# Final RMS norm and output store: squares, scaling and stores redistributed between ScalarE and VectorE

A Trainium2 kernel in raw Bass, reviewed for correctness before it was run.

## The reference

~~~python
import jax, jax.numpy as jnp
from jax import lax
import numpy as np
D_MODEL = 1024
BATCH = 1
SEQ = 256
DEPTH = 1
CONV_WIDTH = D_MODEL
CONV_K = 3
RWKV_HEAD = 64
RWKV_HEADS = D_MODEL // RWKV_HEAD
RWKV_WIDTH = RWKV_HEADS * RWKV_HEAD
DECAY_LORA = 64
AAA_LORA = 64
GATE_LORA = 160
N_EXPERTS = 32
TOP_K = 4
D_FF = D_MODEL
SWIGLU_ALPHA = 1.702
SWIGLU_LIMIT = 7.0
MOE_BLOCK = 256
NORM_EPS = 1e-5
GN_EPS = 64e-5
CONV_COLS = 3 * CONV_WIDTH
RWKV_COLS = 3 * RWKV_WIDTH + DECAY_LORA + AAA_LORA + GATE_LORA
GATE_COLS = 2 * D_MODEL
PROJ_COLS = CONV_COLS + RWKV_COLS + GATE_COLS
kernel_name = "hybrid_conv_rwkv7_moe_block"
def rmsnorm(x, g):
    xf = x.astype(jnp.float32)
    y = xf * lax.rsqrt(jnp.mean(xf * xf, axis=-1, keepdims=True) + NORM_EPS)
    return (y * g.astype(jnp.float32)).astype(x.dtype)
def short_conv_mixer(p, conv_w):
    gb, gc, xin = jnp.split(p, 3, axis=-1)
    u = gc * xin
    s = u.shape[1]
    up = jnp.pad(u, ((0, 0), (CONV_K - 1, 0), (0, 0)))
    conv = sum(conv_w[j] * up[:, j:j + s] for j in range(CONV_K))
    return gb * conv
def rwkv7_time_mix(p, mu, w0, w2, a0, a2, g2, k_k, k_a, r_k, ln_g, ln_b):
    f32 = jnp.float32
    bsz, s, _ = p.shape
    p = p.astype(f32)
    p_prev = jnp.pad(p, ((0, 0), (1, 0), (0, 0)))[:, :-1]
    p = p + (p_prev - p) * mu
    r, k, v, wd, ad, gd = jnp.split(
        p, [RWKV_WIDTH, 2 * RWKV_WIDTH, 3 * RWKV_WIDTH,
            3 * RWKV_WIDTH + DECAY_LORA, 3 * RWKV_WIDTH + DECAY_LORA + AAA_LORA], axis=-1)
    w = -jax.nn.softplus(-(w0 + jnp.tanh(wd) @ w2)) - 0.5
    decay = jnp.exp(-jnp.exp(w))
    a = jax.nn.sigmoid(a0 + ad @ a2)
    g = jax.nn.sigmoid(gd) @ g2
    heads = lambda t: t.reshape(bsz, s, RWKV_HEADS, RWKV_HEAD)
    kk = heads(k * k_k)
    kk = kk / jnp.maximum(jnp.sqrt(jnp.sum(kk * kk, axis=-1, keepdims=True)), 1e-12)
    k = k * (1.0 + (a - 1.0) * k_a)
    r_h, k_h, v_h, w_h, a_h = heads(r), heads(k), heads(v), heads(decay), heads(a)
    def step(state, inp):
        r_t, w_t, k_t, v_t, kk_t, a_t = inp
        sa = jnp.einsum('bhij,bhj->bhi', state, kk_t)
        state = (state * w_t[:, :, None, :]
                 + jnp.einsum('bhi,bhj->bhij', -sa, kk_t * a_t)
                 + jnp.einsum('bhi,bhj->bhij', v_t, k_t))
        return state, jnp.einsum('bhij,bhj->bhi', state, r_t)
    xs = tuple(jnp.moveaxis(t, 1, 0) for t in (r_h, w_h, k_h, v_h, kk, a_h))
    s0 = jnp.zeros((bsz, RWKV_HEADS, RWKV_HEAD, RWKV_HEAD), f32)
    _, y = lax.scan(step, s0, xs)
    y = jnp.moveaxis(y, 0, 1)
    mean = jnp.mean(y, axis=-1, keepdims=True)
    var = jnp.mean(jnp.square(y - mean), axis=-1, keepdims=True)
    y = ((y - mean) * lax.rsqrt(var + GN_EPS)).reshape(bsz, s, RWKV_WIDTH) * ln_g + ln_b
    bonus = (jnp.sum(r_h * k_h * r_k, axis=-1, keepdims=True) * v_h).reshape(bsz, s, RWKV_WIDTH)
    return (y + bonus) * g
def clamped_swiglu(u):
    glu, lin = jnp.split(u, 2, axis=-1)
    glu = jnp.minimum(glu, SWIGLU_LIMIT)
    lin = jnp.clip(lin, -SWIGLU_LIMIT, SWIGLU_LIMIT)
    return glu * jax.nn.sigmoid(SWIGLU_ALPHA * glu) * (lin + 1.0)
def moe_ffn(h, router_w, router_b, w1, b1, w2, b2):
    t, d = h.shape
    logits = (h @ router_w + router_b).astype(jnp.float32)
    top_val, top_idx = lax.top_k(logits, TOP_K)
    gates = jax.nn.softmax(top_val, axis=-1).astype(h.dtype)
    n_assign = t * TOP_K
    flat_e = top_idx.reshape(-1)
    order = jnp.argsort(flat_e)
    sorted_e = flat_e[order]
    counts = jnp.bincount(flat_e, length=N_EXPERTS).astype(jnp.int32)
    padded = (counts + MOE_BLOCK - 1) // MOE_BLOCK * MOE_BLOCK
    start = jnp.cumsum(counts) - counts
    padded_end = jnp.cumsum(padded)
    padded_start = padded_end - padded
    slot_sorted = (padded_start[sorted_e] + jnp.arange(n_assign, dtype=jnp.int32) - start[sorted_e]).astype(jnp.int32)
    slot = jnp.zeros((n_assign,), jnp.int32).at[order].set(slot_sorted)
    n_blocks = -(-n_assign // MOE_BLOCK) + N_EXPERTS
    n_slots = n_blocks * MOE_BLOCK
    slot_token = jnp.full((n_slots,), t, jnp.int32).at[slot].set(
        jnp.arange(n_assign, dtype=jnp.int32) // TOP_K)
    block_expert = jnp.minimum(
        jnp.searchsorted(padded_end, jnp.arange(n_blocks, dtype=jnp.int32) * MOE_BLOCK, side='right'),
        N_EXPERTS - 1)
    h_pad = jnp.concatenate([h, jnp.zeros((1, d), h.dtype)], axis=0)
    xb = h_pad[slot_token].reshape(n_blocks, MOE_BLOCK, d)
    def expert_block(args):
        xblk, e = args
        u = xblk @ w1[e] + b1[e]
        return clamped_swiglu(u) @ w2[e] + b2[e]
    yb = lax.map(expert_block, (xb, block_expert)).reshape(n_slots, d)
    return jnp.einsum('tkd,tk->td', yb[slot].reshape(t, TOP_K, d), gates)
def setup_inputs(seed: int = 0) -> dict:
    key = jax.random.key(seed)
    ks = jax.random.split(key, 24)
    L = DEPTH
    nrm = lambda k, shape, scale: jax.random.normal(k, shape, jnp.float32) * scale
    return {
        "x": nrm(ks[0], (BATCH, SEQ, D_MODEL), 1.0),
        "norm_mix_g": 1.0 + nrm(ks[1], (L, D_MODEL), 0.02),
        "w_in": nrm(ks[2], (L, D_MODEL, PROJ_COLS), D_MODEL ** -0.5),
        "conv_w": nrm(ks[3], (L, CONV_K, CONV_WIDTH), CONV_K ** -0.5),
        "shift_mu": jax.random.uniform(ks[4], (L, RWKV_COLS), jnp.float32),
        "decay_w0": jax.random.uniform(ks[5], (L, RWKV_WIDTH), jnp.float32, minval=-6.0, maxval=-1.0),
        "decay_w2": nrm(ks[6], (L, DECAY_LORA, RWKV_WIDTH), 0.1 * DECAY_LORA ** -0.5),
        "iclr_a0": nrm(ks[7], (L, RWKV_WIDTH), 0.5),
        "iclr_a2": nrm(ks[8], (L, AAA_LORA, RWKV_WIDTH), 0.1 * AAA_LORA ** -0.5),
        "gate_g2": nrm(ks[9], (L, GATE_LORA, RWKV_WIDTH), GATE_LORA ** -0.5),
        "k_k": 0.85 + nrm(ks[10], (L, RWKV_WIDTH), 0.02),
        "k_a": 1.0 + nrm(ks[11], (L, RWKV_WIDTH), 0.02),
        "r_k": nrm(ks[12], (L, RWKV_HEADS, RWKV_HEAD), 0.1),
        "ln_x_g": 1.0 + nrm(ks[13], (L, RWKV_WIDTH), 0.02),
        "ln_x_b": nrm(ks[14], (L, RWKV_WIDTH), 0.01),
        "w_out": nrm(ks[15], (L, D_MODEL, D_MODEL), D_MODEL ** -0.5),
        "norm_ffn_g": 1.0 + nrm(ks[16], (L, D_MODEL), 0.02),
        "router_w": nrm(ks[17], (L, D_MODEL, N_EXPERTS), D_MODEL ** -0.5),
        "router_b": nrm(ks[18], (L, N_EXPERTS), 0.01),
        "exp_w1": nrm(ks[19], (L, N_EXPERTS, D_MODEL, 2 * D_FF), D_MODEL ** -0.5),
        "exp_b1": nrm(ks[20], (L, N_EXPERTS, 2 * D_FF), 0.01),
        "exp_w2": nrm(ks[21], (L, N_EXPERTS, D_FF, D_MODEL), D_FF ** -0.5),
        "exp_b2": nrm(ks[22], (L, N_EXPERTS, D_MODEL), 0.01),
        "norm_final_g": 1.0 + nrm(ks[23], (D_MODEL,), 0.02),
    }
def reference(x, norm_mix_g, w_in, conv_w, shift_mu, decay_w0, decay_w2, iclr_a0, iclr_a2,
              gate_g2, k_k, k_a, r_k, ln_x_g, ln_x_b, w_out, norm_ffn_g, router_w, router_b,
              exp_w1, exp_b1, exp_w2, exp_b2, norm_final_g):
    bsz, s, d = x.shape
    h = x
    for l in range(DEPTH):
        xn = rmsnorm(h, norm_mix_g[l])
        p = xn @ w_in[l]
        p_conv, p_rwkv, p_gate = jnp.split(p, [CONV_COLS, CONV_COLS + RWKV_COLS], axis=-1)
        y_conv = short_conv_mixer(p_conv, conv_w[l])
        y_rwkv = rwkv7_time_mix(p_rwkv, shift_mu[l], decay_w0[l], decay_w2[l], iclr_a0[l],
                                iclr_a2[l], gate_g2[l], k_k[l], k_a[l], r_k[l],
                                ln_x_g[l], ln_x_b[l]).astype(h.dtype)
        gate_conv, gate_rwkv = jnp.split(jax.nn.sigmoid(p_gate), 2, axis=-1)
        h = h + (gate_conv * y_conv + gate_rwkv * y_rwkv) @ w_out[l]
        hn = rmsnorm(h, norm_ffn_g[l]).reshape(bsz * s, d)
        h = h + moe_ffn(hn, router_w[l], router_b[l], exp_w1[l], exp_b1[l],
                        exp_w2[l], exp_b2[l]).reshape(bsz, s, d)
    return rmsnorm(h, norm_final_g)
_drawn_inputs = setup_inputs
def setup_inputs(seed=0):
    import zlib
    import numpy as np
    out = dict(_drawn_inputs(seed))
    spreads = {}
    factors = {'decay_w2': 8.0,
     'k_k': 3.589,
     'k_a': 4.402,
     'ln_x_g': 3.316,
     'ln_x_b': 5.148,
     'exp_b1': 8.0,
     'exp_b2': 8.0,
     'norm_final_g': 2.9}
    for name, (base, spread) in spreads.items():
        noise = np.random.default_rng([zlib.crc32(name.encode()), seed]).standard_normal(out[name].shape)
        drawn = base * np.exp(spread * noise) if base else spread * noise
        out[name] = __import__('jax').numpy.asarray(drawn.astype(out[name].dtype))
    for name, factor in factors.items():
        out[name] = (out[name] * factor).astype(out[name].dtype)
    return out
~~~

## The kernel before

This version passed the check below.

Parts that the change does not touch are left out, as marked.

~~~python
from contextlib import ExitStack
import numpy as np
import concourse.bass as bass
from concourse import mybir
ALU = mybir.AluOpType
ACT = mybir.ActivationFunctionType
F32 = mybir.dt.float32
BF16 = mybir.dt.bfloat16
I32 = mybir.dt.int32
U32 = mybir.dt.uint32
AX_X = mybir.AxisListType.X
P = 128
T = 256
D = 1024
TT = T // P
KT = D // P
HEAD = 64
E = 32
TOP = 4
CAP = 64
NORM_EPS, GN_EPS = 1e-5, 64e-5
ALPHA, LIMIT = 1.702, 7.0
KAPPA = float(np.exp(-0.5))
FAR = 1.0e4
COL_GB, COL_GC, COL_XIN = 0, D, 2 * D
COL_R, COL_K, COL_V = 3 * D, 4 * D, 5 * D
COL_LORA = 6 * D
LORA = 288
COL_GATE_CONV = COL_LORA + LORA
COL_GATE_RWKV = COL_GATE_CONV + D
CHUNK = 512
NCH = T // HEAD
CONSTS = [("ident", P), ("above", P), ("head_ones", P), ("ones", P), ("slot", P), ("expert", E),
# ... lines 34 to 40 left out
NCONST = _n
PARAMS = [("norm_mix_g", 8), ("mu_r", 8), ("mu_k", 8), ("mu_v", 8), ("mu_lora", 3), ("w0", 8), ("a0", 8),
# ... lines 43 to 47 left out
NPAR = _n
# ... lines 49 to 64 left out
def build(nc, x, w_in, w_out, norm_ffn_g, norm_final_g, w2, a2, g2, router_w, router_b,
          exp_w1, exp_b1, exp_w2, exp_b2, params, consts, out):
    with ExitStack() as ctx:
        def sb(name, shape, dt=F32):
            return ctx.enter_context(nc.sbuf_tensor(name, shape, dt))
        def sem(name):
            return ctx.enter_context(nc.semaphore(name))
# ... lines 72 to 77 left out
        XN, CS, SW, XI, TMP, BON, G = (arr(flat(i)) for i in (i_XN, i_CS, i_SW, i_XI, i_TMP, i_BON, i_G))
        Y = SW
        N_KEPT = NCONST - 144 - 2 * P
# ... lines 81 to 98 left out
        C = lambda n, w=P: cst[:, C_AT[n]:C_AT[n] + w]
        pc = lambda n, m, h=P: par[0:h, P_AT[n] + m:P_AT[n] + m + 1]
        sums = [ctx.enter_context(nc.psum_tensor(f"sums{t}", [P, D], F32)) for t in range(TT)]
        ps = [sums[i // 2][:, 512 * (i % 2):512 * (i % 2) + 512] for i in range(4)]
        ps += [ctx.enter_context(nc.psum_tensor(f"ps{i}", [P, 512], F32)) for i in range(4, 8)]
        UNIT = KT * HEAD
# ... lines 105 to 113 left out
        HG = (flat(i_CS)[:, 0:1024], flat(i_CS)[:, 1024:2048])
# ... lines 115 to 179 left out
        s_opened = sem("s_opened")
        s_kept = sem("s_kept")
        z_done = sem("z_done")
        z_taken = sem("z_taken")
        u_made = sem("u_made")
        u_taken = sem("u_taken")
        y_made = sem("y_made")
        s_made = sem("s_made")
        s_taken = sem("s_taken")
        wout_done = sem("wout_done")
        xt_done = sem("xt_done")
        rows_added = sem("rows_added")
        rows_turned = sem("rows_turned")
        rows_rooted = sem("rows_rooted")
        half_squares = sem("half_squares")
        bias_made = sem("bias_made")
        hn_made = sem("hn_made")
        hn_weighted = sem("hn_weighted")
        inv_made = sem("inv_made")
        routed = sem("routed")
        ranked = sem("ranked")
        gaps_made = sem("gaps_made")
        gates_made = sem("gates_made")
        rounds_in = sem("rounds_in")
        b2_in = sem("b2_in")
        b1_split = sem("b1_split")
        b2_split = sem("b2_split")
        b2_used = sem("b2_used")
        oh_ready = sem("oh_ready")
        gsel_ready = sem("gsel_ready")
        outs_zeroed = sem("outs_zeroed")
        outs_seeded = sem("outs_seeded")
        half_scaled = sem("half_scaled")
        rows_summed = sem("rows_summed")
        sel1f_ready = sem("sel1f_ready")
        rw_ready = sem("rw_ready")
        gffn_in = sem("gffn_in")
        bf_consts = sem("bf_consts")
        hnt_dve = sem("hnt_dve")
        hnt_act = sem("hnt_act")
        sel_ready = sem("sel_ready")
        gathered = sem("gathered")
        gate_turned = sem("gate_turned")
        xe_ready = sem("xe_ready")
        mask_made = sem("mask_made")
        gt_ready = sem("gt_ready")
        w1_used = sem("w1_used")
        w2_used = sem("w2_used")
        u_free = sem("u_free")
        glu_ready = sem("glu_ready")
        sig_ready = sem("sig_ready")
        act_ready = sem("act_ready")
        act_turned = sem("act_turned")
        at_ready = sem("at_ready")
        y_ready = sem("y_ready")
        combined = sem("combined")
        out_ready = sem("out_ready")
        out_done = sem("out_done")
        lin_ready = sem("lin_ready")
        round_ready = sem("round_ready")
        stream = [((COL_LORA, LORA),)]
        for c0 in (COL_K, COL_R, COL_V, COL_GATE_RWKV):
            stream += [((c0, CHUNK),), ((c0 + CHUNK, CHUNK),)]
        for m in range(0, KT, 2):
            for pair in ((COL_GC, COL_XIN), (COL_GB, COL_GATE_CONV)):
                stream += [tuple((c0 + m * P, 2 * P) for c0 in pair)]
        NIN = len(stream)
        LOADS = [0, 1, 2, 0, 1, 2, 0] + [1, 0] * 5 + [2, 1]
# ... lines 248 to 266 left out
        N_SHIFT, N_FIRST = 27, 19
# ... lines 268 to 276 left out
        BANK_A, BANK_B = (2, 4, 6, 2), (3, 5, 7, 3)
        Z, U, S_, Y_, TURN_Y = 4, 5, 6, 7, (2, 3, 2, 3)
        MERGE_AT = ((0, 1, 1), (0, 0, 0), (0, 1, 1), (0, 1, 0))
# ... lines 280 to 285 left out
        TURNS = (E - 4) // 4
        PARTS = {"e0": ((0, 4), (4, 4), (8, 2), (10, 2)),
# ... lines 288 to 296 left out
        SIDE = {4: side[:], 5: flat(i_SW)}
        AT = {"e0": 8, 0: 14, 1: 10, 2: 6, 3: 2, "w1_30": 14, "w1_31": 6, "w2_30": 6, "w2_31": 10}
# ... lines 299 to 308 left out
        HEADS, TURN, TAIL = ("e0", "e1"), (0, 1, 2, 3), ("w1_30", "w1_31", "w2_30", "w2_31")
# ... lines 310 to 322 left out
        HB = flat(i_XN).rearrange("p (t d) -> p t d", t=TT)
        HN = flat(i_CS).rearrange("p (t d) -> p t d", t=TT)
        XR = HN
        HNT = arr(flat(i_XI))
# ... lines 327 to 364 left out
        def _(sp):
# ... lines 366 to 459 left out
            load_side(1, 4)
            sp.wait_ge(blk_done, len(blocks))
            load_rows(0, "e0", 8, 2)
            sp.wait_ge(wout_done, 2 * TT - 1)
            load_rows(1, "e1", 0, 2)
            sp.wait_ge(wout_done, 2 * TT)
            load_rows(0, "e0", 10, 2)
            load_side(1, 5)
            load_second(1, 1)
            for u in range(4):
                load_expert(2 + u, 2 + u, u, u == 0)
            with sp.Fori(1, TURNS) as i:
                for u in range(4):
                    load_expert(i * 4 + (2 + u), i * 4 + (2 + u), u)
            load_last(0)
            sp.wait_ge(rounds_in, 1)
            n_rounds = sp.value_load(rounds[0:1, 0:1], min_val=1, max_val=4)
            with sp.If(n_rounds > 1):
                with sp.Fori(1, n_rounds) as r:
                    sp.wait_ge(w2_used, r * (4 * E))
                    for k, n in PARTS["e0"]:
                        load_rows(0, "e0", k, n)
                    for k, n in PARTS["e1"][:2]:
                        load_rows(1, "e1", k, n)
                    for k in SIDE:
                        load_side(1, k)
                    load_second(1, r * E + 1)
                    with sp.Fori(0, TURNS) as i:
                        for u in range(4):
                            load_expert(i * 4 + (2 + u), r * E + i * 4 + (2 + u), u)
                    load_last(r * E)
            with sp.Else():
                sp.nop()
            for t in range(TT):
                sp.wait_ge(out_ready, t + 1)
                sp.dma_start(out[0, t * P:(t + 1) * P, :], HB[:, t, :]).then_inc(out_done, 16)
            sp.wait_ge(out_done, 16 * TT)
        @block.tensor
        def _(pe):
            mm = nc.tensor.matmul
            def turned(j):
                return ps[j][:, 0:T] if j < 7 else ps[6][:, T:2 * T]
            pe.wait_ge(ident_in, 16)
            for t in range(TT):
                pe.wait_ge(x_in[t], 16)
                for k in range(KT):
                    last = nc.tensor.transpose(turned(k)[:, t * P:(t + 1) * P],
                                               flat(i_G2)[:, t * D + k * P:t * D + (k + 1) * P], C("ident"))
                    if t == 1:
                        last.then_inc(xt_done, 1)
            pe.wait_ge(ones_made, 1)
            for t in range(TT):
                pe.wait_ge(dve_rms, t + 2)
                last = mm(ps[7][:, t * P:(t + 1) * P], ones_row, scale_diag[:, t * P:(t + 1) * P], start=True, stop=True)
            last.then_inc(norm_spread, 1)
            def bank_free(b):
                if b < 4:
                    pe.wait_ge(xt_weighted, b + 1)
                elif b < N_FIRST:
                    pe.wait_ge(blk_shifted, b - 3)
                else:
                    kind, m = kinds[b - 2]
                    if kind == "shifted":
                        pe.wait_ge(blk_shifted, b - 1)
                    elif kind == "xin":
                        pe.wait_ge(x_mixed, m + 1)
                    elif kind == "gb":
                        pe.wait_ge(gb_mixed, m + 1)
                    else:
                        pe.wait_ge(blk_copied, copies(kind, m))
# ... lines 530 to 845 left out
            OUT = ((4, 5), (0, 1))
# ... lines 847 to 939 left out
            last.then_inc(gathered, 1)
            def first_rows(kind, k0, k1, r, i=None):
                for k in range(k0, k1):
                    side_row = kind == "e1" and k in SIDE
# ... lines 944 to 953 left out
                    last.then_inc(w1_used, 1)
            def second_rows(kind, k0, k1, r, i=None, bank=7, turned_act=actT):
                for row in range(k0, k1):
                    if any(row == a for a, _ in PARTS[kind]):
# ... lines 958 to 988 left out
            def between(it, first=False):
# ... lines 990 to 996 left out
                second_bias(it)
            def expert(kind, it, r, i=None):
                pe.wait_ge(xe_ready, it + 1)
                first_rows(kind, 0, 8, r, i)
# ... lines 1001 to 1039 left out
        def _(act):
# ... lines 1041 to 1045 left out
            for t in range(TT):
                act.wait_ge(x_in[t], 16)
                af(flat(i_SW)[:, 0:D], flat(i_G2)[:, t * D:(t + 1) * D], ACT.Square,
                   accum_out=col[:, t:t + 1]).then_inc(act_rms, 1)
                act.wait_ge(act_rms, t + 1)
            act.wait_ge(dve_rms, 1)
            af(col[:, 4:6], col[:, 2:4], ACT.Sqrt).then_inc(act_rms, 1)
            act.wait_ge(par_in, 16)
            for k in range(KT):
                act.wait_ge(xt_done, k + 1 if k < 6 else KT)
                src = ps[k][:, 0:T] if k < 7 else ps[6][:, T:2 * T]
                af(XN[:, k, :], src, ACT.Copy, scale=pc("norm_mix_g", k)).then_inc(xt_weighted, 1)
            act.wait_ge(dve_rms, 4)
            def take_lora(i, dst, bias=None):
                act.wait_ge(lora_done, i + 1)
                o, src = dst[:, i // 2 % KT if i < 2 * KT else i % KT, :], ps[4 + i % 4][:, 0:T]
                if bias is None:
                    af(o, src, ACT.Copy).then_inc(lora_copied, 1)
                else:
                    af(o, src, ACT.Sigmoid, bias=bias).then_inc(lora_copied, 1)
            def scaled(b):
                h = P if b == 2 else blocks[b][2]
                act.wait_ge(blk_done, b + 1)
                af(shifted(b), bank_of(b)[0:h, 0:T], ACT.Copy, scale=inv[0:h, b:b + 1]).then_inc(blk_scaled, 1)
            act.dma_start(rw, router_w[0].rearrange("(k p) e -> p k e", p=P)).then_inc(late_in, 16)
            act.dma_start(rb, router_b[0:1, :].partition_broadcast(P)).then_inc(late_in, 16)
            act.dma_start(gcol[:], norm_ffn_g[0].rearrange("(k p) -> p k", p=P),
                          allow_slow_non_contiguous=True).then_inc(late_in, 16)
            def take_key(m):
                act.wait_ge(blk_shifted, 4 + m)
                af(KK[:, m, :], Kt[:, m, :], ACT.Copy, scale=pc("k_k", m))
                af(TMP[:, m, :], Kt[:, m, :], ACT.Square, scale=pc("k_k", m)).then_inc(key_made, 1)
            def key_factor(m):
                act.wait_ge(lora_copied, 2 * m + 2)
                af(G[:, m, :], AA[:, m, :], ACT.Identity, scale=pc("k_a", m), bias=inv[:, 27 + m:28 + m]).then_inc(factor_made, 1)
            for b in range(N_FIRST):
                if b in (17, 18):
# ... lines 1083 to 1101 left out
                if b == 13:
                    act.wait_ge(dve_step, 1)
                    af(flat(i_SW), flat(i_SW), ACT.Exp, scale=-KAPPA).then_inc(act_step, 1)
                if b == 14:
                    af(flat(i_TMP), flat(i_CS), ACT.Exp, scale=-KAPPA).then_inc(act_step, 1)
                    act.wait_ge(act_step, 2)
                    af(flat(i_CS), flat(i_CS), ACT.Exp, scale=KAPPA).then_inc(act_step, 1)
                    af(dec[:], dec[:], ACT.Exp, scale=-KAPPA).then_inc(act_step, 1)
            def gate_factor(m):
                b = block_of("gate_rwkv", m)
# ... lines 1112 to 1115 left out
            def take_gc(m):
# ... lines 1117 to 1119 left out
                act.wait_ge(blk_done, b + 1)
                af(u_mix, bank_of(b)[:, 0:T], ACT.Copy).then_inc(blk_copied, 1)
            def gate_conv(m):
                b = block_of("gate_conv", m)
# ... lines 1124 to 1126 left out
            def take_bonus(i):
                act.wait_ge(pe_sum, 2)
                af(flat(i_BON)[:, 512 * i:512 * i + 512], ps[4 + i][:, :], ACT.Copy).then_inc(hs_copied, 1)
            toks = lambda c: slice(HEAD * c, HEAD * c + HEAD)
            by_m = lambda t: t.rearrange("p (m n) -> p m n", m=KT)
            def lower(c):
                act.wait_ge(dve_e[c], 2)
                af(mL[c], ps[BANK_B[c]][:, :], ACT.Copy).then_inc(act_e[c], 1)
            def square(c):
                act.wait_ge(pe_e[c], 3)
                af(mA2[c], ps[BANK_A[c]][:, :], ACT.Copy).then_inc(act_e[c], 1)
            def turn_e(c, lv):
                act.wait_ge(pe_e[c], 7 + 3 * lv)
                af(mPT[c], ps[BANK_A[c]][:, :], ACT.Copy).then_inc(act_e[c], 1)
            def turned(c, i, dst):
                act.wait_ge(pe_f[c], 4 + i)
                af(dst[:, :, toks(c)], by_m(ps[BANK_B[c]][:, :]), ACT.Copy).then_inc(act_f[c], 1)
            def take_z(c):
                act.wait_ge(z_done, c + 1)
                af(zb, ps[Z][:, :], ACT.Copy).then_inc(z_taken, 1)
            def take_u(c):
                if c:
                    act.wait_ge(y_made, c)
                act.wait_ge(u_made, c + 1)
                af(ub, ps[U][:, :], ACT.Copy).then_inc(u_taken, 1)
            def square_y(c):
                if c:
                    act.wait_ge(y_var, c)
                act.wait_ge(y_made, c + 1)
                af(sq, ps[Y_][:, :], ACT.Square).then_inc(y_squared, 1)
            def root_y(c):
                act.wait_ge(y_var, c + 1)
                af(gn[:, c % 2, 2, :], gn[:, c % 2, 1, :], ACT.Sqrt, scale=1.0 / HEAD,
                   bias=col[:, 31:32]).then_inc(y_root, 1)
            scaled(19 + 0)
            take_bonus(0)
# ... lines 1163 to 1249 left out
            GC_rows = flat(i_GC).rearrange("p (t d) -> p t d", t=TT)
            def part(s_, t):
                if s_ == 0:
                    act.wait_ge(hn_made, t + 1)
                else:
                    act.wait_ge(h3_left, 2 * t + s_)
                af(H3[:, t, s_, :], HN[:, t, :] if s_ == 0 else h3tmp[t], ACT.Copy).then_inc(h3_cast, 1)
            def take_hb(t, half):
                act.wait_ge(rows_turned, 2 * t + half + 1)
                af(HNT[:, 4 * half:4 * half + 4, t * P:(t + 1) * P],
                   ps[(2, 6)[t] + half][:, :].rearrange("p (k n) -> p k n", k=4), ACT.Copy).then_inc(hnt_act, 1)
            def square_half(half):
                act.wait_ge(rows_added, 3 + half)
                af(flat(i_GC)[:, 1536:2048], HB[:, 1, 512 * half:512 * half + 512], ACT.Square,
                   accum_out=col[:, 32 + half:33 + half]).then_inc(half_squares, 1)
            act.wait_ge(b2_split, 6)
            act.wait_ge(rows_added, 2)
            af(HN[:, 0, :], HB[:, 0, :], ACT.Square, accum_out=col[:, 8:9]).then_inc(act_chain, 1)
            act.wait_ge(act_chain, 1)
            af(col[:, 12:13], col[:, 8:9], ACT.Sqrt, scale=1.0 / D, bias=col[:, 30:31]).then_inc(rows_rooted, 1)
            take_hb(0, 1)
            part(0, 0)
# ... lines 1272 to 1275 left out
            square_half(1)
            act.wait_ge(half_squares, 2)
            act.wait_ge(bias_made, 1)
            af(col[:, 13:14], col[:, 33:34], ACT.Sqrt, scale=1.0 / D, bias=col[:, 34:35]).then_inc(rows_rooted, 1)
            act.wait_ge(hn_weighted, 2)
            act.wait_ge(inv_made, 1)
            af(HN[:, 1, :], HN[:, 1, :], ACT.Copy, scale=col[:, 15:16]).then_inc(hn_made, 1)
            part(0, 1)
            act.wait_ge(gaps_made, 1)
            af(ge[:, :, 0:TOP], ge[:, :, 0:TOP], ACT.Exp).then_inc(gates_made, 1)
            act.wait_ge(gathered, 1)
            af(xe, ps[6][:, :], ACT.Copy).then_inc(xe_ready, 1)
            part(1, 1)
            part(2, 1)
            act.wait_ge(h3_cast, 6)
            act.dma_start(gfin, norm_final_g.partition_broadcast(P)).then_inc(gfin_in, 16)
            act.wait_ge(rounds_in, 1)
            n_rounds = act.value_load(rounds[0:1, 0:1], min_val=1, max_val=4)
            with act.Fori(0, n_rounds) as r:
                def swiglu_gate(it):
                    act.wait_ge(glu_ready, it + 1)
                    af(sig, glu, ACT.Sigmoid, scale=ALPHA).then_inc(sig_ready, 1)
                def take_rows(it):
                    act.wait_ge(gathered, it + 1)
                    af(xe, ps[6][:, :], ACT.Copy).then_inc(xe_ready, 1)
                def take_act(it, dst=actT):
                    act.wait_ge(act_turned, it + 1)
                    af(dst, ps[4][:, :], ACT.Copy).then_inc(at_ready, 1)
                with act.Fori(0, E - 1) as e:
                    swiglu_gate(r * E + e)
                    take_rows(r * E + e + 1)
                    take_act(r * E + e)
                swiglu_gate(r * E + (E - 1))
                take_rows(r * E + E)
                take_act(r * E + (E - 1), last_actT)
            af(gn[:, 0, 0, 0:1], col[:, 31:32], ACT.Sqrt)
            def square_half(t, half):
                act.wait_ge(last_sum, n_rounds * 2 + t)
                if not half:
                    act.wait_ge(half_scaled, 2 * t + 1)
                af(GC_rows[:, t, 512 * half:512 * half + 512], ps[2 * t + half], ACT.Square,
                   accum_out=col[:, 32 + 2 * t + half:33 + 2 * t + half]).then_inc(half_squares, 1)
            def root_rows(t):
                act.wait_ge(rows_summed, t + 1)
                af(col[:, 20 + t:21 + t], col[:, 36 + t:37 + t], ACT.Sqrt, scale=1.0 / D, bias=col[:, 30:31]).then_inc(rows_rooted, 1)
            square_half(0, 1)
            square_half(0, 0)
            square_half(1, 1)
            root_rows(0)
            square_half(1, 0)
            root_rows(1)
        @block.gpsimd
        def _(pool):
            nb = 3 * E
            ptt, pcp = nc.gpsimd.tensor_tensor, nc.gpsimd.tensor_copy
            by_m = lambda t: t.rearrange("p (m n) -> p m n", m=KT)
            def first_e(c):
                pool.wait_ge(dve_e[c], 1)
                ptt(by_m(mE[c]), by_m(mAT[c]), C("ident64", 64).unsqueeze(1).to_broadcast([P, KT, HEAD]),
                    ALU.add).then_inc(e1_made[c], 1)
            per_feature = lambda name: par[:, P_AT[name]:P_AT[name] + KT].unsqueeze(2).to_broadcast([P, KT, T])
            nc.gpsimd.memset(ones_row, 1.0).then_inc(ones_made, 1)
            pool.wait_ge(xt_done, KT)
            pool.wait_ge(act_rms, 2)
            pool.wait_ge(const_rest, 32)
            pool.wait_ge(b1_in, 48)
            pcp(b1s[0:nb, :], b1f[0:nb, :]).then_inc(b1_split, 1)
            pool.wait_ge(b1_split, 1)
            ptt(b1f[0:nb, :], b1f[0:nb, :], b1s[0:nb, :], ALU.subtract).then_inc(b1_split, 1)
            pool.wait_ge(b1_split, 2)
            pcp(b1m, b1f[0:nb, :]).then_inc(b1_split, 1)
            pool.wait_ge(b1_split, 3)
            pcp(b1s[E:2 * E, :], b1m[E:2 * E, :]).then_inc(b1_split, 1)
            pool.wait_ge(b1_split, 4)
            ptt(b1f[2 * E:nb, :], b1f[2 * E:nb, :], b1m[2 * E:nb, :], ALU.subtract).then_inc(b1_split, 1)
            pool.wait_ge(b1_split, 5)
            pcp(b1s[2 * E:nb, :], b1f[2 * E:nb, :]).then_inc(b1_split, 1)
            pool.wait_ge(b1_split, 6)
            pool.sem_inc(b1_split, 1)
            pool.wait_ge(b2_in, 48)
            nc.gpsimd.tensor_copy(b2s, b2f).then_inc(b2_split, 1)
            pool.wait_ge(b2_split, 1)
            nc.gpsimd.tensor_tensor(b2f, b2f, b2s, ALU.subtract).then_inc(b2_split, 1)
            pool.wait_ge(b2_split, 2)
            nc.gpsimd.tensor_copy(b2m, b2f).then_inc(b2_split, 1)
# ... lines 1361 to 1372 left out
            pool.wait_ge(dve_step, 6)
            ptt(BON, BON, per_feature("ln_b"), ALU.add).then_inc(factors_ready, 1)
            pool.wait_ge(factors_ready, 1)
            pool.wait_ge(scr_used, KT)
# ... lines 1377 to 1384 left out
            nc.gpsimd.memset(zeros, 0.0).then_inc(bf_consts, 1)
            def left(t, s_):
                pool.wait_ge(h3_cast, 3 * t + s_ + 1)
                ptt(h3tmp[t], HN[:, t, :] if s_ == 0 else h3tmp[t], H3[:, t, s_, :], ALU.subtract).then_inc(h3_left, 1)
            left(0, 0)
            left(0, 1)
# ... lines 1391 to 1394 left out
        def _(v):
# ... lines 1396 to 1403 left out
            def root_mean(src, dst, signal):
                ts(col[:, dst:dst + 2], col[:, src:src + 2], 1.0 / D, NORM_EPS, ALU.mult, ALU.add).then_inc(signal, 1)
            nc.vector.memset(col[:, 30:31], NORM_EPS)
            link(nc.vector.memset(col[:, 31:32], GN_EPS))
# ... lines 1408 to 1412 left out
            for t in range(TT):
                ts(scale_diag[:, t * P:(t + 1) * P], C("ident"), col[:, 6 + t:7 + t], None, ALU.mult).then_inc(dve_rms, 1)
            v.wait_ge(norm_spread, 1)
            for k in range(KT):
# ... lines 1417 to 1425 left out
            def shift(b):
# ... lines 1427 to 1429 left out
                o = shifted(b)
                stt(o[:, 1:T], bank_of(b)[0:h, 0:T - 1], mu, o[:, 1:T], ALU.mult, ALU.add).then_inc(blk_shifted, 1)
            def bonus(m):
                v.wait_ge(blk_shifted, 12 + m)
                stt(BON[:, m, :], R[:, m, :], pc("r_k", m), Kt[:, m, :], ALU.mult, ALU.mult).then_inc(bonus_made, 1)
            def receptance(m):
                v.wait_ge(bonus_made, m + 1)
# ... lines 1437 to 1455 left out
            v.wait_ge(pe_sum, 1)
            ts(nrm, ps[4][:, 0:T], 1e-24, None, ALU.max).then_inc(norm_max, 1)
            v.wait_ge(norm_root, 1)
            nc.vector.reciprocal(nrm, nrm).then_inc(norm_inv, 1)
            shift(13)
            v.wait_ge(factor_made, KT)
# ... lines 1462 to 1502 left out
            def convolve(m):
                v.wait_ge(x_mixed, m + 1)
                link(ts(XI[:, m, :], u_mix, pc("conv2", m), None, ALU.mult))
                link(stt(XI[:, m, 1:], u_mix[:, 0:T - 1], pc("conv1", m), XI[:, m, 1:], ALU.mult, ALU.add))
                stt(XI[:, m, 2:], u_mix[:, 0:T - 2], pc("conv0", m), XI[:, m, 2:], ALU.mult, ALU.add).then_inc(conv_done, 1)
            def gate_in(m):
                b = block_of("gb", m)
# ... lines 1510 to 1516 left out
            def add_conv(m):
                v.wait_ge(scr_used, KT + m + 1)
                v.wait_ge(merged, NCH)
                tt(Y[:, m, :], Y[:, m, :], XI[:, m, :], ALU.add).then_inc(conv_added, 1)
            by_m = lambda t: t.rearrange("p (m n) -> p m n", m=KT)
            mask = lambda n: C(n, 64).unsqueeze(1).to_broadcast([P, KT, HEAD])
# ... lines 1523 to 1540 left out
            def series(c, h):
                v.wait_ge(e1_made[c], 1)
                v.wait_ge(pe_e[c], 4 + h)
                tt(mE[c] if h == 2 else mS[c], mE[c], ps[BANK_A[c]][:, :], ALU.add).then_inc(dve_e[c], 1)
            def corner(c, lv):
                v.wait_ge(pe_e[c], 8 + 3 * lv)
                masked(mP[c], BANK_B[c], ("pair8", "pair16", "pair32")[lv], dve_e[c])
            def joined(c, lv):
                v.wait_ge(pe_e[c], 9 + 3 * lv)
                tt(mE[c], mE[c], ps[BANK_A[c]][:, :], ALU.add).then_inc(dve_e[c], 1)
            def advance(c):
                v.wait_ge(s_made, c + 1)
# ... lines 1553 to 1556 left out
            def variance(c):
                v.wait_ge(y_squared, c + 1)
                nc.vector.tensor_reduce(stat(c, 1), by_m(sq), AX_X, ALU.add).then_inc(y_var, 1)
            def normed(c):
                v.wait_ge(y_root, c + 1)
# ... lines 1562 to 1570 left out
            def merge(c):
                v.wait_ge(y_gated, c + 1)
                v.wait_ge(factors_ready, 2)
                tt(Y[:, :, toks(c)], Y[:, :, toks(c)], BON[:, :, toks(c)], ALU.add).then_inc(merged, 1)
            link(tt(Kt, Kt, CS, ALU.mult))
            v.sem_inc(dve_step, 1)
# ... lines 1577 to 1711 left out
            def choose(t):
# ... lines 1713 to 1719 left out
                link(tt(hot[:, t], C("expert", E).unsqueeze(2).to_broadcast([P, E, TOP]),
                        mif[:, t, 0:TOP].unsqueeze(1).to_broadcast([P, E, TOP]), ALU.is_equal))
                nc.vector.tensor_reduce(msk[:, t, :], hot[:, t], AX_X, ALU.max).then_inc(mask_made, 1)
            OUT = ((4, 5), (0, 1))
            v.wait_ge(xres_in, 16 * TT)
# ... lines 1725 to 1727 left out
            def add_rows(t, half):
                s_ = slice(512 * half, 512 * half + 512)
                v.wait_ge(wout_done, 2 * t + half + 1)
                tt(HB[:, t, s_], XR[:, t, s_], ps[OUT[t][half]][:, :], ALU.add).then_inc(rows_added, 1)
            def take_hb(t, half):
                v.wait_ge(rows_turned, 2 * t + half + 1)
                cp(HNT[:, 4 * half:4 * half + 4, t * P:(t + 1) * P],
                   ps[(2, 6)[t] + half][:, :].rearrange("p (k n) -> p k n", k=4)).then_inc(hnt_dve, 1)
            def weigh(half):
                s_ = slice(512 * half, 512 * half + 512)
                v.wait_ge(rows_added, 3 + half)
                tt(HN[:, 1, s_], HB[:, 1, s_], gffn[:, s_], ALU.mult).then_inc(hn_weighted, 1)
            def rank(t, bank):
                v.wait_ge(mask_made, t + 1)
# ... lines 1742 to 1748 left out
            link(nc.vector.reciprocal(col[:, 14:15], col[:, 12:13]))
            stt(HN[:, 0, :], HB[:, 0, :], col[:, 14:15], gffn, ALU.mult, ALU.mult).then_inc(hn_made, 1)
            add_rows(1, 0)
            weigh(0)
            v.wait_ge(half_squares, 1)
            ts(col[:, 34:35], col[:, 32:33], 1.0 / D, NORM_EPS, ALU.mult, ALU.add).then_inc(bias_made, 1)
            choose(0)
            rank(0, 4)
            ts(sel[:, 0, :], C("slot", CAP), rk[:, 0, 0:1], None, ALU.is_equal).then_inc(sel_ready, 1)
            ts(oh[:], C("ones", CAP)[0:3 * E], cst[0:3 * E, C_AT["pick"]:C_AT["pick"] + 1], None, ALU.mult).then_inc(oh_ready, 1)
            add_rows(1, 1)
            take_hb(1, 1)
            weigh(1)
            v.wait_ge(rows_rooted, 2)
            nc.vector.reciprocal(col[:, 15:16], col[:, 13:14]).then_inc(inv_made, 1)
            v.wait_ge(inv_made, 1)
            choose(1)
            rank(1, 7)
            ts(sel1f, C("slot", CAP), rk[:, 1, 0:1], None, ALU.is_equal).then_inc(sel1f_ready, 1)
            link(tt(ge[:, :, 0:TOP], mx[:, :, 0:TOP], mx[:, :, 0:1].to_broadcast([P, TT, TOP]), ALU.subtract))
            v.sem_inc(gaps_made, 1)
# ... lines 1770 to 1797 left out
            for t in range(TT):
                for half in range(2):
                    cp(ps[2 * t + half], HB[:, t, 512 * half:512 * half + 512]).then_inc(outs_seeded, 1)
            n_rounds = v.value_load(rounds[0:1, 0:1], min_val=1, max_val=4)
            with v.Fori(0, n_rounds) as r:
                def take_first(it):
                    v.wait_ge(w1_used, it * 8 + 8)
                    ts(glu, ps[4][:, :], LIMIT, None, ALU.min).then_inc(glu_ready, 1)
                    ts(lin, ps[5][:, :], LIMIT, -LIMIT, ALU.min, ALU.max).then_inc(u_free, 1)
                    v.wait_ge(u_free, it + 2)
                    v.wait_ge(glu_ready, it + 1)
                    stt(lin, lin, 1.0, glu, ALU.add, ALU.mult).then_inc(lin_ready, 1)
                    v.wait_ge(sig_ready, it + 1)
                    v.wait_ge(lin_ready, it + 1)
                    tt(actb, lin, sig, ALU.mult).then_inc(act_ready, 1)
                def take_gates(it, dst=gts, bank=7):
                    v.wait_ge(gate_turned, it + 1)
                    cp(dst, ps[bank][:, 0:T]).then_inc(gt_ready, 1)
                def take_second(it, dst=yb, bank=7):
                    v.wait_ge(w2_used, it * 4 + 4)
                    cp(dst, ps[bank][:, :]).then_inc(y_ready, 1)
                def start_expert(it, e):
                    v.wait_ge(gathered, it + 1)
                    pick_rows(e + 1)
                    take_first(it)
                    v.wait_ge(combined, it + 1)
                    take_gates(it)
                    pick_gates(e + 1)
                    v.wait_ge(b2_used, it + 1)
                    pick_bias(e + 1)
                with v.Fori(0, E - 2) as e:
                    start_expert(r * E + e, e)
                    take_second(r * E + e)
                start_expert(r * E + (E - 2), E - 2)
                v.wait_ge(gathered, r * E + E)
                pick_rows(E)
                take_gates(r * E + (E - 1), last_gts, 6)
                pick_gates(E)
                take_first(r * E + (E - 1))
                take_second(r * E + (E - 2))
                v.wait_ge(b2_used, r * E + E)
                pick_bias(E)
                take_second(r * E + (E - 1), last_yb, 5)
                v.wait_ge(sel_ready, (r + 1) * E + 1)
                v.wait_ge(gsel_ready, (r + 1) * (2 * E) + 2)
                ts(rk[:], rk[:], -float(CAP), None, ALU.add).then_inc(round_ready, 1)
                v.wait_ge(round_ready, r + 1)
            v.wait_ge(gfin_in, 16)
            def scale_half(t, half):
                s_ = slice(512 * half, 512 * half + 512)
                v.wait_ge(last_sum, n_rounds * 2 + t)
                if half:
                    v.wait_ge(half_squares, 2 * t + 3)
                tt(HG[t][:, s_], ps[2 * t + half], gfin[:, s_], ALU.mult).then_inc(half_scaled, 1)
            def scale_rows(t):
                v.wait_ge(rows_rooted, TT + t + 1)
                link(nc.vector.reciprocal(col[:, 22 + t:23 + t], col[:, 20 + t:21 + t]))
                v.wait_ge(half_scaled, 2 * t + 2)
                ts(HB[:, t, :], HG[t], col[:, 22 + t:23 + t], None, ALU.mult).then_inc(out_ready, 1)
            def sum_row(t):
                v.wait_ge(half_squares, 2 * t + 4)
                tt(col[:, 36 + t:37 + t], col[:, 32 + 2 * t:33 + 2 * t], col[:, 33 + 2 * t:34 + 2 * t], ALU.add).then_inc(rows_summed, 1)
            scale_half(0, 0)
            scale_half(0, 1)
            sum_row(0)
            scale_half(1, 0)
            scale_rows(0)
            scale_half(1, 1)
            sum_row(1)
            scale_rows(1)
_DIRECT = ["x", "w_in", "w_out", "norm_ffn_g", "norm_final_g", "decay_w2", "iclr_a2", "gate_g2", "router_w",
           "router_b", "exp_w1", "exp_b1", "exp_w2", "exp_b2"]
def kernel(**inputs):
    import concourse.bacc as bacc
    from concourse.bass_utils import run_bass_kernel_spmd
    nc = bacc.Bacc("TRN2", target_bir_lowering=False, num_devices=1)
    arrays = {n: np.ascontiguousarray(inputs[n]) for n in _DIRECT}
    mu = np.asarray(inputs["shift_mu"])[0]
    lora = np.concatenate([mu[3 * D:], np.zeros(3 * P - LORA, np.float32)])
    conv = np.asarray(inputs["conv_w"])[0]
    one = lambda n: np.asarray(inputs[n]).reshape(-1)
    parts = [one("norm_mix_g"), mu[0:D], mu[D:2 * D], mu[2 * D:3 * D], lora, one("decay_w0"), one("iclr_a0"),
             one("k_k"), one("k_a"), one("r_k"), one("ln_x_g"), one("ln_x_b"), conv[0], conv[1], conv[2]]
    arrays["params"] = np.ascontiguousarray(np.concatenate([p.reshape(-1, P) for p in parts]).T)
    arrays["consts"] = constants()
    args = [nc.dram_tensor(f"in_{n}", a.shape, mybir.dt.from_np(a.dtype), kind="ExternalInput").ap()
            for n, a in arrays.items()]
    args.append(nc.dram_tensor("out_0", (1, T, D), F32, kind="ExternalOutput").ap())
    build(nc, *args)
    r = run_bass_kernel_spmd(nc, [{f"in_{n}": a for n, a in arrays.items()}], core_ids=[0])
    return r.results[0]["out_0"]
~~~

## The change

The change shortens the kernel's tail. ScalarE now squares a whole 1024-column row of `sums[t]` in one ACTIVATE whose accumulator gives the row's sum, which removes the half-row sums and the VectorE add that joined them. VectorE meanwhile weights the first half of each row by `gfin`, then finishes the second half straight from PSUM in one `scalar_tensor_tensor` once the inverse root is known. ScalarE scales the last half-row and stores it from its own queue, so the closing work and the stores overlap.

~~~diff
--- before.py
+++ after.py
@@ -209,9 +209,9 @@
         gsel_ready = sem("gsel_ready")
         outs_zeroed = sem("outs_zeroed")
         outs_seeded = sem("outs_seeded")
         half_scaled = sem("half_scaled")
-        rows_summed = sem("rows_summed")
+        rows_inverted = sem("rows_inverted")
         sel1f_ready = sem("sel1f_ready")
         rw_ready = sem("rw_ready")
         gffn_in = sem("gffn_in")
         bf_consts = sem("bf_consts")
@@ -489,12 +489,13 @@
                             load_expert(i * 4 + (2 + u), r * E + i * 4 + (2 + u), u)
                     load_last(r * E)
             with sp.Else():
                 sp.nop()
-            for t in range(TT):
-                sp.wait_ge(out_ready, t + 1)
-                sp.dma_start(out[0, t * P:(t + 1) * P, :], HB[:, t, :]).then_inc(out_done, 16)
-            sp.wait_ge(out_done, 16 * TT)
+            sp.wait_ge(out_ready, 2)
+            sp.dma_start(out[0, 0:P, :], HB[:, 0, :]).then_inc(out_done, 16)
+            sp.wait_ge(out_ready, 3)
+            sp.dma_start(out[0, P:2 * P, 512:1024], HB[:, 1, 512:1024]).then_inc(out_done, 16)
+            sp.wait_ge(out_done, 16 * 3)
         @block.tensor
         def _(pe):
             mm = nc.tensor.matmul
             def turned(j):
@@ -1308,23 +1309,20 @@
                 swiglu_gate(r * E + (E - 1))
                 take_rows(r * E + E)
                 take_act(r * E + (E - 1), last_actT)
             af(gn[:, 0, 0, 0:1], col[:, 31:32], ACT.Sqrt)
-            def square_half(t, half):
+            def root_rows(t):
                 act.wait_ge(last_sum, n_rounds * 2 + t)
-                if not half:
-                    act.wait_ge(half_scaled, 2 * t + 1)
-                af(GC_rows[:, t, 512 * half:512 * half + 512], ps[2 * t + half], ACT.Square,
-                   accum_out=col[:, 32 + 2 * t + half:33 + 2 * t + half]).then_inc(half_squares, 1)
-            def root_rows(t):
-                act.wait_ge(rows_summed, t + 1)
+                af(GC_rows[:, t, :], sums[t][:, :], ACT.Square, accum_out=col[:, 36 + t:37 + t]).then_inc(half_squares, 1)
+                act.wait_ge(half_squares, t + 3)
                 af(col[:, 20 + t:21 + t], col[:, 36 + t:37 + t], ACT.Sqrt, scale=1.0 / D, bias=col[:, 30:31]).then_inc(rows_rooted, 1)
-            square_half(0, 1)
-            square_half(0, 0)
-            square_half(1, 1)
             root_rows(0)
-            square_half(1, 0)
             root_rows(1)
+            act.wait_ge(half_scaled, 2)
+            act.wait_ge(rows_inverted, 2)
+            af(HB[:, 1, 0:512], HG[1][:, 0:512], ACT.Copy, scale=col[:, 23:24]).then_inc(half_scaled, 1)
+            act.wait_ge(half_scaled, 3)
+            act.dma_start(out[0, P:2 * P, 0:512], HB[:, 1, 0:512]).then_inc(out_done, 16)
         @block.gpsimd
         def _(pool):
             nb = 3 * E
             ptt, pcp = nc.gpsimd.tensor_tensor, nc.gpsimd.tensor_copy
@@ -1842,30 +1840,26 @@
                 v.wait_ge(gsel_ready, (r + 1) * (2 * E) + 2)
                 ts(rk[:], rk[:], -float(CAP), None, ALU.add).then_inc(round_ready, 1)
                 v.wait_ge(round_ready, r + 1)
             v.wait_ge(gfin_in, 16)
-            def scale_half(t, half):
-                s_ = slice(512 * half, 512 * half + 512)
+            def weigh_half(t):
                 v.wait_ge(last_sum, n_rounds * 2 + t)
-                if half:
-                    v.wait_ge(half_squares, 2 * t + 3)
-                tt(HG[t][:, s_], ps[2 * t + half], gfin[:, s_], ALU.mult).then_inc(half_scaled, 1)
-            def scale_rows(t):
+                tt(HG[t][:, 0:512], ps[2 * t], gfin[:, 0:512], ALU.mult).then_inc(half_scaled, 1)
+            def finish_half(t):
+                v.wait_ge(rows_inverted, t + 1)
+                return stt(HB[:, t, 512:1024], ps[2 * t + 1], col[:, 22 + t:23 + t], gfin[:, 512:1024], ALU.mult, ALU.mult)
+            def invert(t):
                 v.wait_ge(rows_rooted, TT + t + 1)
-                link(nc.vector.reciprocal(col[:, 22 + t:23 + t], col[:, 20 + t:21 + t]))
-                v.wait_ge(half_scaled, 2 * t + 2)
-                ts(HB[:, t, :], HG[t], col[:, 22 + t:23 + t], None, ALU.mult).then_inc(out_ready, 1)
-            def sum_row(t):
-                v.wait_ge(half_squares, 2 * t + 4)
-                tt(col[:, 36 + t:37 + t], col[:, 32 + 2 * t:33 + 2 * t], col[:, 33 + 2 * t:34 + 2 * t], ALU.add).then_inc(rows_summed, 1)
-            scale_half(0, 0)
-            scale_half(0, 1)
-            sum_row(0)
-            scale_half(1, 0)
-            scale_rows(0)
-            scale_half(1, 1)
-            sum_row(1)
-            scale_rows(1)
+                nc.vector.reciprocal(col[:, 22 + t:23 + t], col[:, 20 + t:21 + t]).then_inc(rows_inverted, 1)
+            weigh_half(0)
+            weigh_half(1)
+            invert(0)
+            v.wait_ge(half_scaled, 1)
+            v.wait_ge(rows_inverted, 1)
+            ts(HB[:, 0, 0:512], HG[0][:, 0:512], col[:, 22:23], None, ALU.mult).then_inc(out_ready, 1)
+            finish_half(0).then_inc(out_ready, 1)
+            invert(1)
+            finish_half(1).then_inc(out_ready, 1)
 _DIRECT = ["x", "w_in", "w_out", "norm_ffn_g", "norm_final_g", "decay_w2", "iclr_a2", "gate_g2", "router_w",
            "router_b", "exp_w1", "exp_b1", "exp_w2", "exp_b2"]
 def kernel(**inputs):
     import concourse.bacc as bacc
~~~

## The check

The check is the build for the chip, then a run in the instruction-level simulator with its race detector on. The run must end, and the outputs must be finite and agree with the reference within bounds. The ways it can end:

A. it passes
B. a data race: two accesses to the same memory (SBUF, PSUM or DRAM) that nothing orders, a PSUM bank conflict among them
C. a semaphore race: a wait that different increments can meet, or an increment or clear that is not ordered with a wait and can change what the wait sees
D. deadlock or hang: instructions wait on each other for ever, whether the build finds the cycle, the simulator stops, or the run times out
E. NaN or inf turns up in an output or on the way
F. wrong values: finite, but they differ from the reference by more than the check allows
G. a read of memory that was never written or still holds another tile's data, or an access out of bounds
H. the build refuses the kernel: no space, an operand or instruction that the hardware rules do not allow, or a check of the builder such as low-precision accumulation
I. the chip stops the program with an error

## The review, before the run

**PSUM banks of `sums[t]` (least trusted).** `ps[2 * t]` and `ps[2 * t + 1]` are the two 512-column fp32 halves of `sums[t]`, so each is one 2 KiB bank.

- ScalarE, in `root_rows(t)`, waits for `last_sum >= n_rounds * 2 + t`. It then runs `af(GC_rows[:, t, :], sums[t][:, :], ACT.Square, ...)`, which reads both banks.
- VectorE, in `weigh_half(t)`, waits for the same `last_sum` value. It then runs `tt(HG[t][:, 0:512], ps[2 * t], gfin[:, 0:512], ALU.mult)`, which reads the first of those banks.

No semaphore passes between these two reads. Both engines can be released by the same PE increment, and both use all 128 partitions of bank 0.

With the skill's rates, Square spends about 512/1.2 = 427 ns streaming bank 0. The fp32 `tensor_tensor` takes about (512+151)/0.96 = 690 ns, so the two overlap.

For t = 1 nothing orders `weigh_half(1)` against `root_rows(1)` on bank 2 either. VectorE reaches it about 0.7 µs after the first release, and ScalarE after about 1.04 µs plus a Sqrt.

The Trainium skill's PSUM page says two engines may not be in one bank and quadrant at once. It includes ScalarE-read against VectorE-read, and reports an error and wrong read data.

The earlier code separated exactly these reads. ScalarE began with half 1 while VectorE took half 0. They then swapped under `act.wait_ge(half_scaled, 2 * t + 1)` and `v.wait_ge(half_squares, 2 * t + 3)`. Both waits are gone and nothing replaces them.

`finish_half(t)` is safe. It reads bank 2t+1 after `rows_inverted >= t + 1`, which follows reciprocal, `rows_rooted`, Sqrt and the completed Square of that row. While `finish_half(0)` reads bank 1, ScalarE is on banks 2 and 3.

**Semaphore counts.**
- `half_squares`: the earlier phase leaves 2, as its wait for 2 shows. The new Squares raise it to 3 and 4, matching `t + 3`.
- `rows_rooted`: 2 from before, then 3 and 4, matching `TT + t + 1`.
- `rows_inverted`: 1 and 2, both from VectorE.
- `half_scaled`: VectorE makes 1 and 2. ScalarE adds the third only after waiting for 2, so its wait for 3 has one meaning.
- `out_ready`: 1 and 2 cover both halves of row tile 0, and 3 covers the second half of tile 1. SP waits for 2 and then 3.
- `out_done`: three DMAs of 16 on two queues, and the only wait is for the full 48.

No wait cycle appears. The first squares and weightings depend on `last_sum`, the weightings also on the earlier `gfin_in`, and the rest is a forward chain.

**SBUF.**
- In the tail `HB[:, 1, 0:512]` is written only by ScalarE, after `half_scaled >= 2` and `rows_inverted >= 2`. Its store waits for 3. VectorE's writes to `HB` in the tail are disjoint from it.
- `HG[0][:, 0:512]` is read after `half_scaled >= 1`.
- `GC_rows` covers the same total area as before and is scratch for ScalarE.
- `col[:, 36 + t]` is written by the accumulator and read by Sqrt after its own wait. `col[:, 22 + t]` is read only after `rows_inverted`.

**Shapes and hardware rules.** The ACTIVATE reads 1024 fp32 columns across two banks, which the skill allows on trn2. `finish_half` has one PSUM tensor input and one SBUF tensor input, which is legal. Copy with a per-partition scale is already used in the kernel.

**Stores and numerics.** Columns 0:512 and 512:1024 of row tile 1 are both stored, and tile 0 is stored whole. The arithmetic is still sum·gfin/sqrt(mean square + eps). Summing 1024 squares in one accumulator is harmless in fp32.

The remaining doubt is whether the detector counts two reads of one bank as a conflict. The removed interlocks had little other purpose, which suggests that it does.

Chances: A 20%, B 71%, C 3%, D 1%, E 0.5%, F 1.5%, G 1%, H 1%, I 1%.

Forecast: B

## The result

The version failed with a data race.

~~~text
PsumBankConflict: PSUM bank conflict (core 0): Activation READ(sums0) and the earlier DVE READ(sums0) both use PSUM bank 0, partitions 0-31, and nothing orders them: the earlier instruction is DVE instruction #604 and engine Activation is only synchronized with DVE instructions through #602. Two engines may not access one 2048-byte PSUM bank within the same 32-partition quadrant at the same time, reads included and whether or not their bytes overlap (here partitions 0-127 on DVE and 0-127 on Activation): the bank is one single-ported RAM per partition and the hardware does not arbitrate. On trn2 the NEFF runs to completion and NRT reports TRAINIUM_NC_ERROR_TYPE_PSUM_COLLISION (NRT_EXEC_COMPLETED_WITH_ERR, code 1004), a colliding read can return corrupted data and a colliding Activation or DVE write is mostly dropped; measured for every pairing of a PE write, an Activation read or write and a DVE read or write in one block, clean across quadrants and across banks. Order the two with a semaphore wait, or put them on different banks. (neuron-cc's scheduler fences such pairs, in a pass concourse does not run; Tile serializes the accesses to each PSUM bank.)
Prior Instruction I-6334 : DVE TensorTensor wait:S[last_sum]>=R[DVE_tmp_6331] out=[dt.float32@work_set+2048:[[14336, 128], [1, 512]]] in=[dt.float32@sums0_set:[[1024, 128], [1, 512]], dt.float32@work_set+7168:[[14336, 128], [1, 512]]] op=AluOpType.mult  update:S[half_scaled]++1
Current Instruction I-5439 : ACT Activation wait:S[last_sum]>=R[Activation_tmp_5436] out=[dt.float32@work_set+4096:[[14336, 128], [1, 1024]], dt.float32@col_set+36:[[64, 128], [1, 1]]] in=[dt.float32@sums0_set:[[1024, 128], [1, 1024]], 0, 1, 0] func=ActivationFunctionType.Square  update:S[half_squares]++1
~~~

## The repair

A later version passed the same check. Against the failing version:

~~~diff
--- before.py
+++ after.py
@@ -204,19 +204,19 @@
         b2_in = sem("b2_in")
         b1_split = sem("b1_split")
         b2_split = sem("b2_split")
         b2_used = sem("b2_used")
         oh_ready = sem("oh_ready")
         gsel_ready = sem("gsel_ready")
         outs_zeroed = sem("outs_zeroed")
         outs_seeded = sem("outs_seeded")
         half_scaled = sem("half_scaled")
-        rows_inverted = sem("rows_inverted")
+        rows_summed = sem("rows_summed")
         sel1f_ready = sem("sel1f_ready")
         rw_ready = sem("rw_ready")
         gffn_in = sem("gffn_in")
         bf_consts = sem("bf_consts")
         hnt_dve = sem("hnt_dve")
         hnt_act = sem("hnt_act")
         sel_ready = sem("sel_ready")
         gathered = sem("gathered")
         gate_turned = sem("gate_turned")
@@ -1304,27 +1304,34 @@
                     af(dst, ps[4][:, :], ACT.Copy).then_inc(at_ready, 1)
                 with act.Fori(0, E - 1) as e:
                     swiglu_gate(r * E + e)
                     take_rows(r * E + e + 1)
                     take_act(r * E + e)
                 swiglu_gate(r * E + (E - 1))
                 take_rows(r * E + E)
                 take_act(r * E + (E - 1), last_actT)
             af(gn[:, 0, 0, 0:1], col[:, 31:32], ACT.Sqrt)
+            def square_half(t, half):
+                act.wait_ge(last_sum, n_rounds * 2 + t)
+                if not half:
+                    act.wait_ge(half_scaled, t + 1)
+                af(GC_rows[:, t, 512 * half:512 * half + 512], ps[2 * t + half], ACT.Square,
+                   accum_out=col[:, 32 + 2 * t + half:33 + 2 * t + half]).then_inc(half_squares, 1)
             def root_rows(t):
-                act.wait_ge(last_sum, n_rounds * 2 + t)
-                af(GC_rows[:, t, :], sums[t][:, :], ACT.Square, accum_out=col[:, 36 + t:37 + t]).then_inc(half_squares, 1)
-                act.wait_ge(half_squares, t + 3)
+                act.wait_ge(rows_summed, t + 1)
                 af(col[:, 20 + t:21 + t], col[:, 36 + t:37 + t], ACT.Sqrt, scale=1.0 / D, bias=col[:, 30:31]).then_inc(rows_rooted, 1)
+            square_half(0, 1)
+            square_half(0, 0)
+            square_half(1, 1)
             root_rows(0)
+            square_half(1, 0)
             root_rows(1)
-            act.wait_ge(half_scaled, 2)
-            act.wait_ge(rows_inverted, 2)
+            act.wait_ge(norm_inv, 3)
             af(HB[:, 1, 0:512], HG[1][:, 0:512], ACT.Copy, scale=col[:, 23:24]).then_inc(half_scaled, 1)
             act.wait_ge(half_scaled, 3)
             act.dma_start(out[0, P:2 * P, 0:512], HB[:, 1, 0:512]).then_inc(out_done, 16)
         @block.gpsimd
         def _(pool):
             nb = 3 * E
             ptt, pcp = nc.gpsimd.tensor_tensor, nc.gpsimd.tensor_copy
             by_m = lambda t: t.rearrange("p (m n) -> p m n", m=KT)
             def first_e(c):
@@ -1838,30 +1845,34 @@
                 take_second(r * E + (E - 1), last_yb, 5)
                 v.wait_ge(sel_ready, (r + 1) * E + 1)
                 v.wait_ge(gsel_ready, (r + 1) * (2 * E) + 2)
                 ts(rk[:], rk[:], -float(CAP), None, ALU.add).then_inc(round_ready, 1)
                 v.wait_ge(round_ready, r + 1)
             v.wait_ge(gfin_in, 16)
             def weigh_half(t):
                 v.wait_ge(last_sum, n_rounds * 2 + t)
                 tt(HG[t][:, 0:512], ps[2 * t], gfin[:, 0:512], ALU.mult).then_inc(half_scaled, 1)
-            def finish_half(t):
-                v.wait_ge(rows_inverted, t + 1)
-                return stt(HB[:, t, 512:1024], ps[2 * t + 1], col[:, 22 + t:23 + t], gfin[:, 512:1024], ALU.mult, ALU.mult)
+            def sum_row(t):
+                v.wait_ge(half_squares, 2 * t + 4)
+                tt(col[:, 36 + t:37 + t], col[:, 32 + 2 * t:33 + 2 * t], col[:, 33 + 2 * t:34 + 2 * t], ALU.add).then_inc(rows_summed, 1)
             def invert(t):
                 v.wait_ge(rows_rooted, TT + t + 1)
-                nc.vector.reciprocal(col[:, 22 + t:23 + t], col[:, 20 + t:21 + t]).then_inc(rows_inverted, 1)
+                nc.vector.reciprocal(col[:, 22 + t:23 + t], col[:, 20 + t:21 + t]).then_inc(norm_inv, 1)
+                v.wait_ge(norm_inv, t + 2)
+            def finish_half(t):
+                return stt(HB[:, t, 512:1024], ps[2 * t + 1], col[:, 22 + t:23 + t], gfin[:, 512:1024], ALU.mult, ALU.mult)
             weigh_half(0)
             weigh_half(1)
+            sum_row(0)
             invert(0)
             v.wait_ge(half_scaled, 1)
-            v.wait_ge(rows_inverted, 1)
             ts(HB[:, 0, 0:512], HG[0][:, 0:512], col[:, 22:23], None, ALU.mult).then_inc(out_ready, 1)
+            sum_row(1)
             finish_half(0).then_inc(out_ready, 1)
             invert(1)
             finish_half(1).then_inc(out_ready, 1)
 _DIRECT = ["x", "w_in", "w_out", "norm_ffn_g", "norm_final_g", "decay_w2", "iclr_a2", "gate_g2", "router_w",
            "router_b", "exp_w1", "exp_b1", "exp_w2", "exp_b2"]
 def kernel(**inputs):
     import concourse.bacc as bacc
     from concourse.bass_utils import run_bass_kernel_spmd
     nc = bacc.Bacc("TRN2", target_bir_lowering=False, num_devices=1)
~~~

## Why

The fault is a pair of reads of PSUM bank 0 with no order between two engines. VectorE's side is `weigh_half(0)`. After `v.wait_ge(last_sum, n_rounds * 2 + t)` it runs `tt(HG[t][:, 0:512], ps[2 * t], gfin[:, 0:512], ALU.mult)`. ScalarE's side is `root_rows(0)`. After a wait for the same `last_sum` count it runs `af(GC_rows[:, t, :], sums[t][:, :], ACT.Square, ...)`.

`ps[0]` is columns 0 to 511 of `sums[0]`, which is 512 × 4 = 2048 bytes, one whole bank. `sums[0][:, :]` is 1024 columns, so the Square covers that bank and the next. Both reads use all 128 partitions.

The message matches these lines. The prior instruction is a DVE TensorTensor on `sums0_set`, 512 wide, that increments `half_scaled`. The current one is a 1024-wide Square that increments `half_squares` and puts its accumulator in `col_set+36`, the column for t = 0. Each is printed with a wait on `last_sum` alone. ScalarE is synchronized with VectorE through instruction #602, and the TensorTensor is #604, so nothing orders the pair.

The version that passed kept the engines on different banks. ScalarE squared half 1 while VectorE weighted half 0, and they then exchanged halves behind `act.wait_ge(half_scaled, 2 * t + 1)` and `v.wait_ge(half_squares, 2 * t + 3)`. The change joined the two squares and dropped both waits.

The same shape stands at t = 1, `weigh_half(1)` against `root_rows(1)` on bank 2. The report names only bank 0, so that pair is read from the code, not reported.

The repair brings back `square_half`, with these lines doing the work:

- `square_half(0, 1)` reads bank 1 first, while VectorE may be in bank 0.
- `if not half: act.wait_ge(half_scaled, t + 1)` holds the half-0 square until the weighting has finished. For t = 0 it waits for 1, from `weigh_half(0)`. For t = 1 it waits for 2, from `weigh_half(1)`.
- `square_half(1, 1)` reads bank 3, which `weigh_half(1)` does not touch.

VectorE still reads half 1 in `finish_half(t)`. That read follows `invert(t)`, which waits for `rows_rooted`. The root follows `rows_summed`, and `sum_row(t)` waits for `half_squares` at 4 and then 6. Those counts are the two earlier increments plus two per row, so both squares of the row are complete.

This cures the fault, since the bank accesses are now ordered or lie on different banks. `sum_row` and `rows_summed` return because the sum of squares is again in two columns.

Other lines are not part of the cure. Replacing `rows_inverted` by `norm_inv` moves the signal to a semaphore that the kernel already has: one increment was made earlier at `nc.vector.reciprocal(nrm, nrm)`, so the two inverts bring it to 2 and 3. The explicit wait for `half_scaled` at 2 before ScalarE's Copy could go, because `square_half(1, 0)` already waits for 2. Moving the `norm_inv` wait into `invert` and placing `sum_row(1)` before `finish_half(0)` are scheduling.

A smaller repair is to put `act.wait_ge(half_scaled, t + 1)` before the full-row Square. `weigh_half` depends on nothing from that Square, so this adds no cycle. It is not run, and it gives up overlap between the engines.

The evidence does not settle whether this version had a later fault of its own. The third store and the ScalarE Copy are nearly unchanged in the version that passed.

## On a chip

Yes, it can do harm if the two reads overlap in time, which release by the same `last_sum` count allows. The Trainium skill's PSUM page reports that ScalarE reads against VectorE reads of one bank and quadrant raised the collision error on 20 of 20 executes, with status 1004 and mostly wrong data in the colliding reads. Here that could corrupt the sum of squares, the weighted half-row in `HG`, or both.

## The review in hindsight

The review was right. The deciding step was to list, for bank 0, every reader and the semaphore that releases it. Both waited on the same `last_sum` value and neither waited for an increment that the other makes, so "No semaphore passes between these two reads" follows. Comparing with the removed `half_scaled` and `half_squares` waits then showed what had kept the engines apart.

Its closing doubt, whether two reads count as a conflict, could have been smaller. The PSUM page it cites includes reads against reads, and the two removed waits it quotes separated reads of PSUM by the two engines. One detail was assumed: "Both engines can be released by the same PE increment". The increment of `last_sum` is in lines left out, and the argument needs no more than that neither read waits for the other.

## What to carry to other kernels

When a change merges two half-width PSUM reads into one wide read, list every 2 KiB bank the wide access covers and find the other engines' accesses to those banks. Read against read by ScalarE and VectorE in one bank and quadrant needs an order too. Waits that make two engines take turns on halves may be there for the bank and not for the data, so before deleting one, name what else keeps the engines apart. Two waits on the same semaphore value can release both engines together and by themselves order nothing between them.
